# A change to a kernel

A Trainium2 kernel in raw Bass. Each change is traced through the code before it is run; then its result is given, and at the end why.

## The inputs

From the reference program:

~~~python
D_MODEL = 1024
BATCH = 1
SEQ = 512
DEPTH = 1
DEC_BATCH = 1
DEC_SEQ = 64
PAST_LEN = 512
CHUNK = 64
Q_BLOCK = 128
RMS_EPS = 1e-6
SUBLN_EPS = 1e-5
ROPE_THETA = 10000.0
DA_HEADS = 8
DA_DK = 64
DA_DV = 2 * DA_DK
DA_QK_WIDTH = DA_HEADS * 2 * DA_DK
DA_V_WIDTH = DA_HEADS * DA_DV
RG_WIDTH = D_MODEL
RG_BLOCKS = 16
RG_BW = RG_WIDTH // RG_BLOCKS
RG_C = 8.0
CONV_W = 4
N_BRANCH = 2
IN_COLS = 2 * DA_QK_WIDTH + DA_V_WIDTH + 2 * RG_WIDTH + N_BRANCH * D_MODEL
SPLIT_AT = (DA_QK_WIDTH, 2 * DA_QK_WIDTH, 2 * DA_QK_WIDTH + DA_V_WIDTH,
            2 * DA_QK_WIDTH + DA_V_WIDTH + RG_WIDTH, 2 * DA_QK_WIDTH + DA_V_WIDTH + 2 * RG_WIDTH)
MEM_LEN = 256
CA_HEADS = 4
CA_DH = D_MODEL // CA_HEADS
PK_HEADS = 8
PK_DQ = 256
PK_DHALF = PK_DQ // 2
PK_NKEYS = 128
PK_EXPERTS = PK_NKEYS * PK_NKEYS
PK_TOPK = 16
PEER_BLOCK = 256
kernel_name = "hybrid_diffattn_rglru_peer_stream_step"
~~~

The reference program's inputs, by name, type and shape:

~~~text
x_prompt: float32 [1, 512, 1024]
x_sample: float32 [1, 64, 1024]
cache_attn_k: float32 [1, 1, 512, 16, 64]
cache_attn_v: float32 [1, 1, 512, 8, 128]
cache_mem_k: float32 [1, 1, 256, 4, 256]
cache_mem_v: float32 [1, 1, 256, 4, 256]
state_conv: float32 [1, 1, 3, 1024]
state_rglru: float32 [1, 1, 1024]
mem_prompt: float32 [1, 256, 1024]
g_mix: float32 [1, 1024]
w_in: float32 [1, 1024, 7168]
lam_q1: float32 [1, 64]
lam_k1: float32 [1, 64]
lam_q2: float32 [1, 64]
lam_k2: float32 [1, 64]
g_subln: float32 [1, 128]
conv_w: float32 [1, 4, 1024]
conv_b: float32 [1, 1024]
rg_wa: float32 [1, 16, 64, 64]
rg_ba: float32 [1, 1024]
rg_wx: float32 [1, 16, 64, 64]
rg_bx: float32 [1, 1024]
rg_lambda: float32 [1, 1024]
w_out: float32 [1, 1024, 1024]
g_cross: float32 [1, 1024]
g_mem: float32 [1, 1024]
w_cq: float32 [1, 1024, 1024]
w_ck: float32 [1, 1024, 1024]
w_cv: float32 [1, 1024, 1024]
w_co: float32 [1, 1024, 1024]
g_ffn: float32 [1, 1024]
w_pq: float32 [1, 1024, 2048]
pk_keys1: float32 [1, 8, 128, 128]
pk_keys2: float32 [1, 8, 128, 128]
peer_u: float32 [1, 16384, 1024]
peer_v: float32 [1, 16384, 1024]
g_final: float32 [1024]
~~~

## The kernel

This version passes the check below. Parts that the changes do not touch are left out, as marked.

~~~python
import math
import concourse.bass as bass
import numpy as np
from concourse import mybir
F32 = mybir.dt.float32
F32R = mybir.dt.float32r
U32 = mybir.dt.uint32
ALU = mybir.AluOpType
ACT = mybir.ActivationFunctionType
AX = mybir.AxisListType.X
P = 128
D = 1024
KT = D // P
# ... lines 14 to 25 left out
PK_HEADS, NKEYS, TOPK = 8, 128, 16
# ... lines 27 to 29 left out
BANK = 512
BANKS = 8
# ... lines 32 to 41 left out
GROUPS = NKEYS // EG
TB = 32
DENSE = 3
TD = DENSE * P
TBN = TD // TB
SLOTS = PK_HEADS * TOPK
STEPS4 = SLOTS // 2
STEPS = STEPS4 + SLOTS
# ... lines 50 to 69 stand in the diff
    def __init__(self, eng, sem):
        self.eng, self.sem, self.n, self.i, self.per = eng, sem, 0, None, 0
    def done(self, ins):
        self.n += 1
        ins.then_inc(self.sem, 1)
        self.eng.wait_ge(self.sem, self.n if self.i is None else self.i * self.per + self.n)
# ... lines 76 to 80 left out
class Turns:
    def __init__(self):
        self.n, self.i, self.per = 0, None, 0
    def take(self):
        bank, value = self.n % BANKS, self.n // BANKS + 1
        self.n += 1
        return bank, value if self.i is None else self.i * (self.per // BANKS) + value
# ... lines 88 to 92 left out
def projection_turns(turns):
    first = [turns.take() for _ in range(TILES)]
# ... lines 95 to 99 left out
    while len(turning) < TILES:
# ... lines 101 to 116 left out
def encoder_layer(nc: bass.Bass, block, a: dict, o: dict):
    base = (nc.sbuf_base + 31) // 32 * 32
    cursor = [base]
    def put(name, shape, dt=F32, at=None):
        size = int(np.prod(shape[1:])) * 4
        where = cursor[0] if at is None else at
        t = nc.alloc_sbuf_tensor_at(name, shape, dt, offset=where)
# ... lines 124 to 134 left out
    ident = put("ident", [P, P])
    gain_at = cursor[0]
    gain = put("gain", [P, D])
# ... lines 138 to 140 left out
    class Region:
        def __init__(self, start=arena):
            self.at = start
        def put(self, name, shape, dt=F32):
            size = (int(np.prod(shape[1:])) * 4 + 31) // 32 * 32
            t = nc.alloc_sbuf_tensor_at(name, shape, dt, offset=self.at)
# ... lines 147 to 149 left out
    at = 0
# ... lines 151 to 179 left out
    vtok = r.put("vtok", [P, TILES, D])
# ... lines 181 to 196 left out
    osb = r.put("osb", [P, D])
# ... lines 198 to 203 left out
    probs = [nc.alloc_sbuf_tensor_at("probs0", [P, 2, NT], F32, offset=prob_at), r.put("probs1", [P, 2, NT])]
    assert r.at <= vtok_at + (TILES - 1) * D * 4
# ... lines 206 to 208 left out
    mvt = r.put("mvt", [P, 2, MT, D])
    cp = r.put("cp", [P, 2, D])
    cpT = r.put("cpT", [P, D])
# ... lines 212 to 223 left out
    full_work = rank_work(r, "f", PK_HEADS)
    assert r.at <= wL_at
    r = Region()
    hot1 = r.put("hot1", [P, 2, 8, NKEYS])
    hot2 = r.put("hot2", [P, 2, 8, NKEYS])
# ... lines 229 to 232 left out
    after_xn = after_xres + 2 * D * 4
    r = Region(after_xn)
    pqT = r.put("pqT", [P, 2, 4, NT])
    keys = r.put("keys", [P, 2 * PK_HEADS, NKEYS])
    ssb4_at = r.at
    r = Region(after_xn)
    ring = r.put("ring", [P, RING, 2 * D])
    dots = r.put("dots", [P, STEPS])
    acted = r.put("acted", [P, STEPS])
    coef = r.put("coef", [P, STEPS])
    gates_of = r.put("gates_of", [P, STEPS])
    place_of = r.put("place_of", [P, STEPS], U32)
    assert r.at >= ssb4_at + 8192
    yg_at = r.at
    yg = r.put("yg", [P, 2, D])
    ge = r.put("ge", [P, GE_RING, TD])
    iota = r.put("iota", [P, NKEYS])
    fold = r.put("fold", [P, NS_TOK])
    chosen_at = r.at
# ... lines 252 to 258 stand in the diff
    uH = nc.alloc_sbuf_tensor_at("uH", [P, U_RING, KT, P], F32R, offset=wH_at)
    uL = nc.alloc_sbuf_tensor_at("uL", [P, U_RING, KT, P], F32R, offset=wL_at)
    vraw = nc.alloc_sbuf_tensor_at("vraw", [P, V_RING, D], F32, offset=wH_at + half_slots)
    ssb = [nc.alloc_sbuf_tensor_at(f"ssb{i}", [P, 2 * PK_HEADS, NKEYS], F32, offset=at)
           for i, at in enumerate([yg_at, *ssb_at, wL_at + half_slots, ssb4_at])]
    cst = [nc.alloc_sbuf_tensor_at(f"cst{s}", [P, NKEYS, TB], F32, offset=at + half_slots)
# ... lines 265 to 267 left out
    gf = r.put("gf", [P, GF_RING, TD])
    assert r.at <= raw_at
    x2b = [nc.alloc_sbuf_tensor_at(f"x2b{i}", [P, D], F32, offset=at) for i, at in
# ... lines 271 to 276 stand in the diff
    r_d = nc.dram_tensor("r_scratch", (KT, P, NT), F32).ap()
    x2_d = nc.dram_tensor("x2_scratch", (NT, D), F32).ap()
    ge_d = nc.dram_tensor("ge_scratch", (NKEYS, P, TD), F32).ap()
    ss_d = nc.dram_tensor("ss_scratch", (P, 2 * PK_HEADS, NKEYS), F32).ap()
    c_d = nc.dram_tensor("c_scratch", (TBN, P, NKEYS, TB), F32).ap()
    S = nc.alloc_semaphore
    raw_in = [S(f"raw_in{j}") for j in range(2)]
    high_done = S("high_done")
    w_ready = S("w_ready")
    w_free = S("w_free")
    filled = [S(f"filled{b}") for b in range(BANKS)]
    emptied = [S(f"emptied{b}") for b in range(BANKS)]
    ve_step = S("ve_step")
    names = """const_in gain_in gain_used memx_in x_in ssq_clear ssq_ready var_ready std_ready xn_ready acth_done
        out_done lamp_in sp_neg sp_exp sp_one sp_ln lam_sums lam_exp lam_ready conv_done gate_ready m_ready
        root_ready yrec_ready rot_ready rope_in sc_ready nm_ready p_ready a_ready t_ready aT_ready pv_done
        osb_ready ovar_ready ostd_ready on_ready yt_ready merged mh_done ml_done sat_in turned_used mask_in mem_in
        cs_ready cm_ready ce_ready cn_ready ct_ready cpT_ready co_ready ch_done cl_done res_ready x2_store
# ... lines 295 to 301 stand in the diff
     osb_ready, ovar_ready, ostd_ready, on_ready, yt_ready, merged, mh_done, ml_done, sat_in, turned_used, mask_in, mem_in,
     cs_ready, cm_ready, ce_ready, cn_ready, ct_ready, cpT_ready, co_ready, ch_done, cl_done, res_ready, x2_store,
# ... lines 304 to 310 stand in the diff
    sa_store = [S(f"sa_store{j}") for j in range(2)]
    r_store = [S(f"r_store{j}") for j in range(2)]
    k_store = [S(f"k_store{j}") for j in range(2)]
    c_store = [S(f"c_store{j}") for j in range(2)]
    c_in = [S(f"c_in{j}") for j in range(CG_RING)]
    ge_store = [S(f"ge_store{j}") for j in range(GE_RING)]
    ge_in = [S(f"ge_in{j}") for j in range(GE_RING)]
    u_in = [S(f"u_in{j}") for j in range(U_RING)]
    v_in = [S(f"v_in{j}") for j in range(V_RING)]
    gather_in = [S(f"gather_in{j}") for j in range(RING)]
    ss_store = [S(f"ss_store{j}") for j in range(2)]
    y_store = [S(f"y_store{j}") for j in range(2)]
# ... lines 323 to 328 left out
    def halves(b):
        return ps[:, b * BANK:(b + 2) * BANK].rearrange("p (c n) -> p c n", n=BANK)[:, :, 0:HALF]
    @block.sync
    def _(sp):
# ... lines 333 to 338 left out
        for n in range(NKEYS):
# ... lines 340 to 354 left out
        for q in range(V_RING):
            sp.wait_ge(ge_store[q], 16 * NKEYS // GE_RING)
# ... lines 357 to 360 left out
        for q in range(NKEYS - V_RING):
# ... lines 362 to 367 left out
    def _(pool):
        with pool.Fori(0, PRE_CHUNKS // 2) as i:
            for s in range(4):
# ... lines 371 to 375 left out
                pool.sem_inc(taken_up, 1)
# ... lines 377 to 388 left out
        def gather(s):
            if s >= RING:
                pool.wait_ge(acc_done, s - RING + 1)
            if s == STEPS4:
                pool.wait_ge(tile3_ready, 1)
            pool.indirect_dma_start(out=ring[:, s % RING, :], out_offset=None, in_=a["uv"],
                                    in_offset=bass.IndirectOffsetOnAxis(ap=place_of[:, s:s + 1], axis=0))\
                .then_inc(gather_in[s % RING], 16)
        def two_halves(out, of):
            for half in range(2):
                pool.dma_start(out[half * NS_TOK:(half + 1) * NS_TOK, 0:STEPS4],
                               of[0:NS_TOK, half * STEPS4:(half + 1) * STEPS4]).then_inc(picks_in, 16)
        issued = 0
        for n in range(NKEYS):
            low(n)
            if n == PICKS_AT:
                pool.wait_ge(picks_ready, 1)
                two_halves(place_of, eu)
            if n == PICKS_AT + 1:
                pool.wait_ge(ssb_ready, N_PQ * TILES)
                pool.wait_ge(picks_in, 32)
                for s in range(RING):
                    gather(s)
                issued = RING
# ... lines 413 to 419 stand in the diff
            gather(s)
    @block.tensor
    def _(pe):
# ... lines 423 to 443 left out
        def chunk(slot, groups, after=None):
# ... lines 445 to 459 left out
        def feature_chunk(slot, n_tok, n_parts, after=None):
            def make(blk, part):
# ... lines 462 to 466 left out
                return (lambda b: bank(b, n_tok)), terms
            chunk(slot, [make(blk, part) for blk in range(4) for part in range(n_parts)], after)
        def token_group(slot, i, rows, t0):
# ... lines 470 to 473 left out
            return (lambda b: bank(b, CHUNK, rows)), terms
# ... lines 475 to 477 left out
        def turn_tile(i, first, rows):
            pe.wait_ge(xn_ready, first + i + 1)
            for half in range(2):
                b, value = turns.take()
                pe.wait_ge(emptied[b], value)
                for k in range(4):
                    src = xn[0:rows[i], (first + i) % 2, (half * 4 + k) * P:(half * 4 + k + 1) * P]
                    mm = pe.transpose(ps[:, b * BANK + k * rows[i]:b * BANK + (k + 1) * rows[i]], src,
                                      ident[0:rows[i], 0:rows[i]])
# ... lines 487 to 663 left out
        def cross_scores(i):
# ... lines 665 to 667 left out
            for h in range(CA_HEADS):
                out = ps[0:rows, 2 * (i % 2) * BANK + h * MEM:2 * (i % 2) * BANK + (h + 1) * MEM]
                mm = fill(out, [(qcT[:, 2 * h + k, T0[i]:T0[i] + rows], mkT[:, src, 2 * h + k, :]) for k in range(2)])
            mm.then_inc(cs_ready, 1)
        def cross_rest(i):
# ... lines 673 to 676 left out
            for m in range(2 * CA_HEADS):
                b = 4 + m // 4
                mm = pe.transpose(ps[:, b * BANK + (m % 4) * rows:b * BANK + (m % 4 + 1) * rows],
                                  cp[0:rows, i % 2, m * P:(m + 1) * P], ident[0:rows, 0:rows])
# ... lines 681 to 686 left out
            for blk in range(KT):
                h = blk // 2
                out = ps[:, (6 + blk // 4) * BANK + (blk % 4) * rows:(6 + blk // 4) * BANK + (blk % 4 + 1) * rows]
# ... lines 690 to 700 left out
        def scores_of(c):
# ... lines 702 to 705 left out
            for i in SCORED:
                b, value = turns.take()
                pe.wait_ge(emptied[b], value)
                for s in range(4):
                    mm = pe.matmul(ps[0:ROWS[i], b * BANK + s * P:b * BANK + (s + 1) * P],
# ... lines 711 to 719 left out
        def up(n, between):
# ... lines 721 to 724 left out
            for k in range(KT):
                h, l = uH[:, n % U_RING, k, :], uL[:, n % U_RING, k, :]
                for w, (lhs, rhs) in enumerate(((h, actH[:, k, 0:TD]), (h, actL[:, k, 0:TD]), (l, actH[:, k, 0:TD]))):
                    mm = pe.matmul(bank(b, TD), lhs, rhs, start=k == 0 and w == 0, stop=k == KT - 1 and w == 2)
                if k == KT // 2 - 1:
                    between(2 * n)
            mm.then_inc(u_done, 1)
            between(2 * n + 1)
        def turn_choices():
# ... lines 734 to 749 stand in the diff
        def gates_behind(h):
            if h == 2 * TURN_AT + 1:
                turn_choices()
            if h == 2 * HOT_AT - 1:
                pe.wait_ge(chT_copied, DENSE)
            for g in range(HOTS):
                if hot_place(g) == h:
                    c_tokens(g)
        for n in range(NKEYS):
            up(n, gates_behind)
        def down(q):
# ... lines 761 to 766 stand in the diff
                                   start=q == 0, stop=q == NKEYS - 1)
            mm.then_inc(d_done, 1)
        pe.wait_ge(c_copied, 2 * HOTS)
        for q in range(NKEYS):
            down(q)
        pe.wait_ge(acc_done, STEPS)
        pe.wait_ge(fold_ready, 1)
        pe.wait_ge(ge_ready, NKEYS)
        for half in range(2):
            mm = pe.matmul(bank(6 + half, CHUNK, NS_TOK), fold[:, :], yg[:, 0, half * CHUNK:(half + 1) * CHUNK],
# ... lines 777 to 779 left out
    def _(act):
# ... lines 781 to 785 left out
        def skip(n):
            for _ in range(n):
# ... lines 788 to 792 left out
        act.dma_start(ident[:, :], a["ident"]).then_inc(const_in, 16)
# ... lines 794 to 813 left out
        def high_tile(i, pair):
                for half, (b, value) in enumerate(pair):
                    act.wait_ge(filled[b], value)
                    act.activation(actH[:, half * 4:half * 4 + 4, T0[i]:T0[i] + ROWS[i]],
                                   bank(b, 4 * ROWS[i]).rearrange("p (k t) -> p k t", k=4), ACT.Copy)\
# ... lines 819 to 828 left out
        for q in range(N_CK * 4):
            b, value = wait_filled()
            act.activation(mk_sb[:, q, :], bank(b, MEM), ACT.Copy).then_inc(emptied[b], 1)
            act.wait_ge(emptied[b], value + 1)
        act.dma_start(o["mkT"].rearrange("(k p) m -> p k m", p=P), mk_sb[:, :, :]).then_inc(out_done, 16)
        for c in range(N_CV):
            for i in range(MT):
                b, value = wait_filled()
                act.activation(mv_sb[:, i, c * CHUNK:(c + 1) * CHUNK], bank(b), ACT.Copy).then_inc(emptied[b], 1)
# ... lines 838 to 846 left out
        def projections(j, s, first=False, j_old=None, stored=None):
            if not first:
                act.wait_ge(conv_done, j_old + 1)
            for part in range(2):
                b, _ = wait_filled()
                if part == 0:
                    act.activation(rxp[:, s, 3:3 + HALF], bank(b, HALF), ACT.Copy).then_inc(emptied[b], 1)
                else:
                    act.activation(rxp[:, s, 3 + HALF:3 + NP_TOK], bank(b, NP_TOK - HALF), ACT.Copy)
                    act.activation(rxp[:, s, SEG + 3:XPW], ps[:, b * BANK + NP_TOK - HALF:b * BANK + HALF],
                                   ACT.Copy).then_inc(emptied[b], 1)
# ... lines 858 to 860 left out
            for dst, func in ((gel, ACT.Gelu), (sgr, ACT.Sigmoid), (sga, ACT.Sigmoid)):
                if dst is sga and not first:
                    act.wait_ge(sa_store[s], stored)
                for part in range(2):
                    b, value = wait_filled()
                    act.activation(dst[:, s, part * HALF:(part + 1) * HALF], bank(b, HALF), func).then_inc(emptied[b], 1)
# ... lines 867 to 905 left out
        def turned(u):
# ... lines 907 to 914 left out
            b, _ = wait_filled()
# ... lines 916 to 919 left out
        for u, (kind, c, i) in enumerate(TUNITS):
            b, value = turns.take()
            if kind == "v":
                act.wait_ge(filled[b], value)
                act.activation(vtok[0:ROWS[i], i, c * CHUNK:(c + 1) * CHUNK], bank(b, CHUNK, ROWS[i]),
                               ACT.Copy).then_inc(emptied[b], 1)
# ... lines 926 to 969 left out
        def copy_turned(u):
# ... lines 971 to 976 left out
            if i < TILES - 1:
                n = P * (i + 1)
                act.activation(aT[:, u % 2, 0:n], bank(b, n), ACT.Copy).then_inc(aT_ready, 1)
            else:
                n = (PAST // P) * rows
                act.activation(aT[:, u % 2, 0:n], bank(b, n), ACT.Copy)
                act.activation(aT[0:rows, u % 2, n:n + rows], ps[0:rows, b * BANK + n:b * BANK + n + rows],
                               ACT.Copy).then_inc(aT_ready, 1)
        def copy_outputs(i):
            rows = ROWS[i]
            act.wait_ge(pv_done, HEADS * (i + 1))
            act.activation(osb[0:rows, :], ps[0:rows, 6 * BANK:8 * BANK], ACT.Copy).then_inc(osb_ready, 1)
# ... lines 989 to 992 left out
        def merged_high(i):
            act.wait_ge(merged, i + 1)
            act.activation(actH[:, :, T0[i]:T0[i] + ROWS[i]], sat[:, :, 0:ROWS[i]], ACT.Copy).then_inc(mh_done, 1)
# ... lines 996 to 1028 left out
        def norm_behind(variances):
            _, second, turning = projection_turns(turns)
# ... lines 1031 to 1052 left out
        for q in range(N_CQ * 4):
            for part in range(2):
                b, _ = wait_filled()
                act.activation(qcT[:, q, part * HALF:(part + 1) * HALF], bank(b, HALF), ACT.Copy,
                               scale=CA_DH ** -0.5).then_inc(emptied[b], 1)
        def cross_exps(i):
# ... lines 1059 to 1062 left out
            for h in range(CA_HEADS):
                c = 4 * (i % 2) + h
                at = 2 * (i % 2) * BANK + h * MEM
                ins = act.activation(cp[0:rows, i % 2, h * MEM:(h + 1) * MEM], ps[0:rows, at:at + MEM],
# ... lines 1067 to 1069 left out
        for i in range(TILES):
# ... lines 1071 to 1074 left out
            for m in range(2):
                ins = act.activation(cpT[:, m * 4 * rows:(m + 1) * 4 * rows], bank(4 + m, 4 * rows), ACT.Copy)
# ... lines 1077 to 1080 left out
            for m in range(2):
                act.activation(actH[:, 4 * m:4 * m + 4, T0[i]:T0[i] + rows],
                               bank(6 + m, 4 * rows).rearrange("p (k t) -> p k t", k=4), ACT.Copy).then_inc(ch_done, 1)
# ... lines 1084 to 1089 left out
        act.dma_start(iota[:, :], a["iota"]).then_inc(iota_in, 16)
# ... lines 1091 to 1093 left out
        def copy_scores(c):
            for i in SCORED:
                b, _ = wait_filled()
                four = slice(4 * c, 4 * c + 4)
                if i == DENSE:
# ... lines 1099 to 1103 left out
                act.activation(dst, bank(b, CHUNK, ROWS[i]).rearrange("p (s n) -> p s n", s=4), ACT.Copy)\
                   .then_inc(emptied[b], 1)
                act.wait_ge(emptied[b], _ + 1)
                act.sem_inc(ssb_ready, 1)
                if i == DENSE:
                    act.dma_start(ss_d[:, four, :], stage[:, c % 2]).then_inc(ss_store[c % 2], 16)
        for c in range(N_PQ):
            for q in range(4):
                for part in range(2):
                    b, _ = wait_filled()
                    act.activation(pqT[:, c % 2, q, part * HALF:(part + 1) * HALF], bank(b, HALF), ACT.Copy)\
# ... lines 1115 to 1117 left out
        def high(n):
# ... lines 1119 to 1121 left out
            else:
                act.wait_ge(w_free, 4 + 2 * (PRE_CHUNKS - 1))
            act.activation(uH[:, n % U_RING].rearrange("p k n -> p (k n)"), uraw[:, n % U_RING, :], ACT.Copy)\
               .then_inc(hi_done, 1)
        for n in range(2):
            high(n)
        copy_scores(N_PQ - 1)
        high(2)
        for j in range(2):
            act.wait_ge(ss_store[j], 16 * N_PQ // 2)
        act.dma_start(ssb[DENSE][:, :, :], ss_d).then_inc(ss_in, 16)
        def gelu(n):
            act.wait_ge(u_done, n + 1)
            if n >= GE_RING:
                act.wait_ge(ge_store[n % GE_RING], 16 * (n // GE_RING))
            act.activation(ge[:, n % GE_RING, :], bank(6 + n % 2, TD), ACT.Gelu).then_inc(ge_ready, 1)
            act.wait_ge(ge_ready, n + 1)
            act.dma_start(ge_d[n], ge[:, n % GE_RING, :]).then_inc(ge_store[n % GE_RING], 16)
        def exps(n, g):
            act.wait_ge(gexp_in, n)
# ... lines 1142 to 1150 stand in the diff
            s = tb % 2
            if g % 4 == 0 and tb >= 2:
                act.wait_ge(c_store[s], 16 * (tb // 2))
            for half in range(2):
# ... lines 1155 to 1161 stand in the diff
        def coefficient(s):
            act.wait_ge(dot_ready, s + 1)
            act.activation(acted[:, s:s + 1], dots[:, s:s + 1], ACT.Gelu).then_inc(acted_ready, 1)
            act.wait_ge(acted_ready, s + 1)
            if s == 0:
                act.wait_ge(picks_in, 64)
            if s == STEPS4:
                act.wait_ge(gates_ready, 3)
            act.activation(coef[:, s:s + 1], acted[:, s:s + 1], ACT.Copy, scale=gates_of[:, s:s + 1])\
               .then_inc(coef_ready, 1)
        for n in range(NKEYS):
            if n + 3 < NKEYS:
                high(n + 3)
# ... lines 1175 to 1184 stand in the diff
                exps(1, chosen[0:NS_TOK, DENSE, 2, :])
            if n == EXPD_AT:
                exps(1 + DENSE, chosen[:, 0:DENSE, 2, :])
            if n == TURN_AT:
# ... lines 1189 to 1197 stand in the diff
                act.wait_ge(u_done, NKEYS)
                for i in range(TILES):
                    act.dma_start(x2b[i][0:ROWS[i], :], x2_d[T0[i]:T0[i] + ROWS[i], :]).then_inc(x2_in, 16)
                act.dma_start(gain[:, :], a["gains"][4]).then_inc(gain_in, 16)
        for j, i in enumerate(LAST):
# ... lines 1203 to 1210 left out
            act.wait_ge(y_ready, j + 1)
# ... lines 1212 to 1215 left out
    def _(ve):
        turns = Turns()
        step = Steps(ve, ve_step)
# ... lines 1219 to 1222 left out
        def skip(n):
            for _ in range(n):
# ... lines 1225 to 1227 left out
        def normalise(n_tiles, src, n):
# ... lines 1229 to 1234 left out
            ve.tensor_scalar(rstd, sm["ssq"][:, 0:n_tiles], 1.0 / D, RMS_EPS, ALU.mult, ALU.add).then_inc(var_ready, 1)
# ... lines 1236 to 1254 left out
        def low_parts(tile, i, take):
            for half, (b, value) in enumerate(take):
                ve.wait_ge(acth_done, 2 * tile + half + 1)
                cut = (slice(None), slice(half * 4, half * 4 + 4), slice(T0[i], T0[i] + ROWS[i]))
                ve.tensor_tensor(actL[cut], bank(b, 4 * ROWS[i]).rearrange("p (k t) -> p k t", k=4),
# ... lines 1260 to 1268 left out
        ve.tensor_scalar(one, exp_, 1.0, None, ALU.add).then_inc(sp_one, 1)
# ... lines 1270 to 1272 left out
        step.done(ve.tensor_reduce(lamt[:, 0:1], lamp[:, 0:DK], AX, ALU.add))
        ve.tensor_reduce(lamt[:, 1:2], lamp[:, 2 * DK:3 * DK], AX, ALU.add).then_inc(lam_sums, 1)
        ve.wait_ge(sp_ln, 1)
        step.done(ve.tensor_scalar(mag, one, -1.0, None, ALU.add))
# ... lines 1277 to 1351 left out
        for u, (kind, c, i) in enumerate(TUNITS):
# ... lines 1353 to 1358 left out
            if kind != "v":
# ... lines 1360 to 1380 left out
                ve.tensor_tensor(rot[0:rows, r, :], rot1[0:rows, :], rot2[0:rows, :], ALU.add).then_inc(rot_ready, 1)
# ... lines 1382 to 1397 left out
        def combine(u):
# ... lines 1399 to 1411 left out
            ve.scalar_tensor_tensor(p1, p1, rz[:, 0:1], p2, ALU.mult, ALU.add).then_inc(a_ready, 1)
# ... lines 1413 to 1421 left out
        def merge(i):
# ... lines 1423 to 1436 left out
            ve.tensor_tensor(sat[:, :, 0:rows], sat[:, :, 0:rows], rt[:, :, 0:rows], ALU.add).then_inc(merged, 1)
# ... lines 1438 to 1456 left out
        def project_and_norm(n, variances):
# ... lines 1458 to 1461 left out
            for c, groups in enumerate((first, second)):
                for i, (b, value) in enumerate(groups):
# ... lines 1464 to 1466 left out
                    ve.tensor_tensor(part, part, bank(b, CHUNK, rows), ALU.add).then_inc(emptied[b], 1)
# ... lines 1468 to 1472 left out
                    ve.tensor_scalar(rstd, sm["ssq"][0:rows, i:i + 1], 1.0 / D, RMS_EPS, ALU.mult, ALU.add)\
# ... lines 1474 to 1487 left out
        def cross_maxima(i):
# ... lines 1489 to 1491 left out
            rows, at = ROWS[i], 2 * (i % 2) * BANK
            ve.tensor_reduce(sm["nmax"][0:rows, 4 * (i % 2):4 * (i % 2) + 4],
                             ps[0:rows, at:at + 2 * BANK].rearrange("p (h n) -> p h n", h=CA_HEADS), AX, ALU.max,
                             negate=True).then_inc(cm_ready, 1)
        def cross_low(i):
            rows = ROWS[i]
            for m in range(2):
                ve.wait_ge(ch_done, 2 * i + m + 1)
                cut = (slice(None), slice(4 * m, 4 * m + 4), slice(T0[i], T0[i] + rows))
                ve.tensor_tensor(actL[cut], bank(6 + m, 4 * rows).rearrange("p (k t) -> p k t", k=4),
                                 actH[cut].bitcast(F32), ALU.subtract).then_inc(cl_done, 1)
        cross_maxima(0)
        for i in range(TILES):
# ... lines 1505 to 1511 left out
            ve.tensor_tensor(heads, heads, rz.unsqueeze(2).broadcast_to([rows, CA_HEADS, MEM]), ALU.mult)\
# ... lines 1513 to 1520 left out
        def best_of(n, values, best_values, best_places, rows):
# ... lines 1522 to 1530 left out
            for s in range(n):
                ins = ve.max(best_values[0:rows, s, 8:16], values[0:rows, s, :])
            step.done(ins)
# ... lines 1534 to 1546 stand in the diff
        def accumulate(s):
# ... lines 1548 to 1561 stand in the diff
        def rank(i, first, n, work, between):
            rows, at = ROWS[i], min(i, DENSE)
            pick, top, topi, topf, best, besti, bestf = work
            mine = slice(first * TOPK, (first + n) * TOPK)
# ... lines 1566 to 1571 left out
            for grid, xs, ys in ((sums[0:rows, :, 0:WIDE * TOPK], slice(0, WIDE), slice(0, TOPK)),
                                 (sums[0:rows, :, WIDE * TOPK:GRID], slice(WIDE, TOPK), slice(0, NARROW))):
                shape = [rows, n, xs.stop - xs.start, ys.stop]
                ins = ve.tensor_tensor(grid.rearrange("p h (x y) -> p h x y", y=ys.stop),
                                       pairs[:, :, 0, xs].unsqueeze(3).broadcast_to(shape),
                                       pairs[:, :, 1, ys].unsqueeze(2).broadcast_to(shape), ALU.add)
# ... lines 1578 to 1586 left out
            ve.tensor_scalar(whole, p, 1.0 / TOPK, -0.5 * (TOPK - 1) / TOPK, ALU.mult, ALU.add)
            step.done(ve.tensor_scalar(other, p, 1.0 / NARROW, -0.5 * (NARROW - 1) / NARROW, ALU.mult, ALU.add))
            ve.tensor_scalar(whole, whole, ROUND, None, ALU.add)
            step.done(ve.tensor_scalar(other, other, ROUND, None, ALU.add))
            ve.tensor_scalar(whole, whole, -ROUND, None, ALU.add)
            step.done(ve.tensor_scalar(other, other, -ROUND, float(WIDE - WIDE * TOPK // NARROW), ALU.add, ALU.add))
            step.done(ve.tensor_tensor(whole, whole, other, ALU.max))
            ve.scalar_tensor_tensor(place, whole, -float(TOPK), p, ALU.mult, ALU.add)
            step.done(ve.scalar_tensor_tensor(other, whole, -float(NARROW), p, ALU.mult, ALU.add))
            step.done(ve.scalar_tensor_tensor(place, other, -float(WIDE * TOPK - WIDE * NARROW), place, ALU.add, ALU.max))
            if i == DENSE:
                ve.wait_ge(picks_in, 64)
            g = chosen[0:rows, at, 2, mine].rearrange("p (h t) -> p h t", t=TOPK)
            ins = ve.tensor_tensor(g, best[0:rows], best[0:rows, :, 0:1].broadcast_to([rows, n, TOPK]), ALU.subtract)
            if first + n == PK_HEADS:
# ... lines 1602 to 1607 left out
            for half in range(2):
                step.done(ve.tensor_tensor(flat, bestf[0:rows, half].rearrange("p h t -> p (h t)").unsqueeze(2)
                                           .broadcast_to(long), iota16[0:rows, :].unsqueeze(1).broadcast_to(long),
                                           ALU.is_equal))
                step.done(ve.tensor_tensor(hit, hit, indices[:, :, half].unsqueeze(2).broadcast_to(cube), ALU.mult))
                step.done(ve.tensor_reduce(chosen[0:rows, at, half, mine], flat, AX, ALU.add))
                between()
            between()
        def expert_places(i, out):
            rows = ROWS[i]
            first, second = (chosen[0:rows, DENSE, half, :] for half in range(2))
            step.done(ve.scalar_tensor_tensor(first, first, float(NKEYS), second, ALU.mult, ALU.add))
            step.done(ve.tensor_copy(out, first))
        def normalise_gates(i, rows, out):
            g = chosen[0:rows, i, 2, :].rearrange("p (h t) -> p h t", t=TOPK)
            total = sm["pk"][0:rows, 8:16]
            step.done(ve.tensor_reduce(total, g, AX, ALU.add))
            step.done(ve.reciprocal(total, total))
            step.done(ve.tensor_tensor(out.rearrange("p (h t) -> p h t", t=TOPK), g,
                                       total.unsqueeze(2).broadcast_to([rows, PK_HEADS, TOPK]), ALU.mult))
        ve.wait_ge(iota_in, 16)
        def rank_pair(i, c):
            ve.wait_ge(ssb_ready, c * TILES + SCORED.index(i) + 1)
            rank(i, 2 * c, 2, pair_work, nothing)
        for i, c in ((4, 0), (0, 0), (4, 1), (0, 1), (4, 2), (4, 3)):
            rank_pair(i, c)
        expert_places(4, eu[0:NS_TOK, :])
        ve.sem_inc(picks_ready, 1)
        for c in (2, 3):
            rank_pair(0, c)
# ... lines 1638 to 1665 stand in the diff
                normalise_gates(DENSE, P, gates_of[:, STEPS4:STEPS])
                ve.sem_inc(gates_ready, 2)
            if g >= 2:
# ... lines 1669 to 1680 stand in the diff
            g = q // EG
            ve.wait_ge(ge_in[q % GE_RING], 16 * (q // GE_RING + 1))
            if q % EG == 0:
                ve.wait_ge(c_in[g % CG_RING], 16 * (g // CG_RING + 1))
            if q >= GF_RING:
                ve.wait_ge(d_done, q - GF_RING + 1)
# ... lines 1687 to 1697 stand in the diff
        def add_residual(j):
            i = LAST[j]
            rows = ROWS[i]
            if i == 3:
                part = yg[:, 1, :]
            elif i == 4:
                ve.wait_ge(folded, 1)
                part = ps[0:rows, 6 * BANK:8 * BANK]
            else:
                ve.wait_ge(d_done, NKEYS)
                part = ps[:, 2 * i * BANK:(2 * i + 2) * BANK]
            ve.tensor_tensor(x2b[i][0:rows, :], x2b[i][0:rows, :], part, ALU.add).then_inc(res_ready, 1)
        add_residual(0)
        for j, i in enumerate(LAST):
# ... lines 1712 to 1716 left out
            ve.tensor_scalar(rstd, sm["ssq"][0:rows, i:i + 1], 1.0 / D, RMS_EPS, ALU.mult, ALU.add)\
# ... lines 1718 to 1720 left out
            ve.scalar_tensor_tensor(yout[0:rows, j % 2, :], x2b[i][0:rows, :], rstd, gain[0:rows, :],
                                    ALU.mult, ALU.mult).then_inc(y_ready, 1)
INPUTS = ["wts", "wu", "wv", "uv", "ident", "x", "mem", "gains", "par", "lamp", "gsub", "ropec", "ropes", "ropen", "mask", "ckT", "cv",
          "cmkT", "cmv", "keysT", "iota"]
OUTPUTS = {"y": (NT, D), "k": (NT, D), "v": (NT, D), "mkT": (D, MEM), "mv": (MEM, D), "cstate": (P, KT, 6),
           "hstate": (P, KT, 2)}
def layout(p):
    p = {name: np.asarray(value) for name, value in p.items()}
    f32 = np.float32
    def pieces(w):
        n = w.shape[1] // CHUNK
        return w.reshape(2, 4, P, n, CHUNK).transpose(3, 0, 2, 1, 4).reshape(2 * n, P, PIECE)
    w_in = p["w_in"][0]
    q, k, v, rx, rg, ga, gr = (w_in[:, c * D:(c + 1) * D] for c in range(7))
    recurrent = np.concatenate([w[:, j * P:(j + 1) * P] for j in range(N_RG) for w in (rx, rg, gr, ga)], axis=1)
    u, v_rows = p["peer_u"][0], p["peer_v"][0]
    wu = u.reshape(NKEYS, NKEYS, KT, P).transpose(1, 3, 2, 0).reshape(NKEYS, P, D)
    wv = v_rows.reshape(NKEYS, NKEYS, D).transpose(1, 0, 2)
# ... lines 1739 to 1741 left out
    def columns(x):
        return np.moveaxis(x.reshape(x.shape[:-1] + (KT, P)), (-2, -1), (0, 1))
    par = np.zeros((KT, P, PAR_N), f32)
    for at, w in ((0, p["rg_wa"][0]), (P, p["rg_wx"][0])):
# ... lines 1746 to 1748 left out
    for at, name in ((PAR_CB, "conv_b"), (PAR_BA, "rg_ba"), (PAR_BX, "rg_bx")):
# ... lines 1750 to 1753 left out
    lamp = np.concatenate([np.broadcast_to(lams, (P, 4 * DK)), p["rg_lambda"][0].reshape(KT, P).T], axis=1)
# ... lines 1755 to 1763 left out
    keys = np.stack([p["pk_keys1"][0], p["pk_keys2"][0]], axis=1).reshape(2 * PK_HEADS, NKEYS, P)
    arrays = {
        "wts": wts, "wu": wu, "wv": wv, "uv": np.concatenate([u, v_rows], axis=1), "ident": np.eye(P, dtype=f32),
        "x": np.concatenate([p["x_prompt"][0], p["x_sample"][0]]), "mem": p["mem_prompt"][0],
        "gains": np.broadcast_to(gains[:, None, :], (5, P, D)), "par": par, "lamp": lamp,
        "gsub": p["g_subln"][0][:, None], **rope, "mask": mask,
        "ckT": p["cache_attn_k"][0, 0].reshape(PAST, HEADS, P).transpose(1, 2, 0),
        "cv": p["cache_attn_v"][0, 0].reshape(PAST // P, P, D).transpose(1, 0, 2),
        "cmkT": p["cache_mem_k"][0, 0].reshape(MEM, D).T, "cmv": p["cache_mem_v"][0, 0].reshape(MEM, D),
        "keysT": keys.transpose(2, 0, 1), "iota": np.broadcast_to(np.arange(P, dtype=f32), (P, P)),
# ... lines 1774 to 1795 left out
~~~

## The check

Each version is built for the chip and then run in the instruction-level simulator with its race detector on. The run must end, and the outputs must be finite and agree with the reference within bounds. A version can fail by a data race, a semaphore race, a deadlock, NaN or inf, wrong values, a read of memory that it has not written, or a refusal by the build. The simulator fills memory that was never written with NaN and refuses most reads of bytes that still belong to an earlier tile. The race detector takes semaphore waits and drains, with what follows from them, as order. Queue order serves between TensorE's matmuls and transposes, except in the row-tile case below; on another engine it does not order a compute instruction's write after an earlier compute instruction's read, whatever the distance. It also counts as data races, when nothing orders them, two engines on one PSUM bank and 32-partition quadrant, reads included; two matmuls from different row tiles of one tiling mode into one bank and quadrant; and two Pool instructions in which different Q7 cores both read or both write the same 16 partitions, the cores being counted from each operand's start partition. A wait on an engine's compute instruction covers its earlier compute instructions. Most reads of SBUF or PSUM bytes last written under another tensor's name are refused, padding included.

## Change 1, to the kernel above

~~~diff
--- before.py
+++ after.py
@@ -50,20 +50,15 @@
 RING = 4
 U_RING = V_RING = GE_RING = GF_RING = CG_RING = 4
 HOTS = TD // 8
-PICKS_AT, GATES_AT, EXP4_AT, EXPD_AT, TURN_AT, EXP3_AT, HOT_AT, HOT_TO = 5, 13, 5, 54, 60, 78, 75, 127
-RANK_STEPS = 8
-RANKED = 3 * RANK_STEPS
-EARLY_STEPS = 64
+PICKS_AT, GATES_AT, EXP4_AT, EXPD_AT, TURN_AT, EXP3_AT, HOT_AT, HOT_TO = 5, 16, 5, 42, 48, 56, 54, 127
+EARLY_STEPS = STEPS4
+LAG = 2
 WIDE, NARROW = 4, 4
 GRID = WIDE * TOPK + (TOPK - WIDE) * NARROW
 def hot_place(g):
     return 2 * HOT_AT + g * 2 * (HOT_TO - HOT_AT) // HOTS
 def hot_of_step(s):
-    return (s - RANKED) * HOTS // (EARLY_STEPS - RANKED)
-def step_place(s):
-    if s < RANKED:
-        return 12 + int(2.5 * (s + 1))
-    return hot_place(hot_of_step(s)) // 2 if s < EARLY_STEPS else 2 * NKEYS
+    return s * HOTS // EARLY_STEPS
 NEG = -3.0e38
 ROUND = 1.5 * 2.0 ** 23
 class Steps:
@@ -252,7 +247,7 @@
     chosen = r.put("chosen", [P, DENSE + 1, 3, SLOTS])
     eu = r.put("eu", [P, SLOTS], U32)
     assert r.at <= nc.sbuf_usable_end, r.at
-    chosenT = nc.alloc_sbuf_tensor_at("chosenT", [P, 3, TD], F32, offset=chosen_at)
+    chosenT = nc.alloc_sbuf_tensor_at("chosenT", [P, 2, TD], F32, offset=chosen_at)
     iota16 = iota[:, 0:TOPK]
     stage = nc.alloc_sbuf_tensor_at("stage", [P, 2, 4, NKEYS], F32, offset=gain_at)
     uraw = nc.alloc_sbuf_tensor_at("uraw", [P, U_RING, D], F32, offset=raw_at)
@@ -271,6 +266,10 @@
            enumerate([wH_at + i * D * 4 for i in range(4)] + [wL_at])]
     yout = nc.alloc_sbuf_tensor_at("yout", [P, 2, D], F32, offset=wL_at + D * 4)
     ps = nc.alloc_psum_tensor("ps", [P, BANKS * BANK], F32)
+    iota_ps = ps[:, 3 * BANK + TD:4 * BANK]
+    gates_ps = ps[:, 3 * BANK:3 * BANK + TD]
+    yg4 = ps[:, 4 * BANK:6 * BANK]
+    C_BANKS = 3
     def bank(b, n=BANK, rows=P):
         return ps[0:rows, b * BANK:b * BANK + n]
     sa_d = nc.dram_tensor("sa_scratch", (KT, P, NT), F32).ap()
@@ -295,7 +294,7 @@
         keys_in iota_in ssb_ready gexp_in gexp_out chosen_ready chT_ready chT_copied
         hot_ready c_filled c_copied u_done ge_ready gf_ready d_done hi_done lo_done rows_in picks_ready picks_in
         dot_ready acted_ready coef_ready acc_done gates_ready tile3_ready fold_ready folded
-        x2_in y_ready taken_up ss_in""".split()
+        x2_in y_ready taken_up ss_in iota_copied yg4_copied""".split()
     (const_in, gain_in, gain_used, memx_in, x_in, ssq_clear, ssq_ready, var_ready, std_ready, xn_ready, acth_done,
      out_done, lamp_in, sp_neg, sp_exp, sp_one, sp_ln, lam_sums, lam_exp, lam_ready, conv_done, gate_ready, m_ready,
      root_ready, yrec_ready, rot_ready, rope_in, sc_ready, nm_ready, p_ready, a_ready, t_ready, aT_ready, pv_done,
@@ -304,7 +303,7 @@
      keys_in, iota_in, ssb_ready, gexp_in, gexp_out, chosen_ready, chT_ready, chT_copied,
      hot_ready, c_filled, c_copied, u_done, ge_ready, gf_ready, d_done, hi_done, lo_done, rows_in, picks_ready, picks_in,
      dot_ready, acted_ready, coef_ready, acc_done, gates_ready, tile3_ready, fold_ready, folded,
-     x2_in, y_ready, taken_up, ss_in) = [S(name) for name in names]
+     x2_in, y_ready, taken_up, ss_in, iota_copied, yg4_copied) = [S(name) for name in names]
     ck_in = [S(f"ck_in{j}") for j in range(2)]
     cv_in = [S(f"cv_in{j}") for j in range(2)]
     par_in = [S(f"par_in{j}") for j in range(2)]
@@ -413,7 +412,7 @@
             if n == GATES_AT:
                 pool.wait_ge(gates_ready, 1)
                 two_halves(gates_of, chosen[:, DENSE, 2, :])
-            while issued >= RING and step_place(issued - RING) + 4 <= n:
+            while RING <= issued < EARLY_STEPS and hot_place(hot_of_step(issued - LAG)) // 2 + 4 <= n:
                 gather(issued)
                 issued += 1
         for s in range(issued, STEPS):
@@ -734,16 +733,17 @@
             pe.wait_ge(chosen_ready, 1)
             for i in range(DENSE):
                 for s in range(3):
-                    mm = pe.transpose(ps[:, i * BANK + s * P:i * BANK + (s + 1) * P], chosen[:, i, s, :], ident[:, :])
+                    at = i * BANK + s * P if s < 2 else 3 * BANK + i * P
+                    mm = pe.transpose(ps[:, at:at + P], chosen[:, i, s, :], ident[:, :])
                 mm.then_inc(chT_ready, 1)
         def c_tokens(g):
             pe.wait_ge(hot_ready, g + 1)
             for half in range(2):
                 q = 2 * g + half
-                if q >= 4:
-                    pe.wait_ge(c_copied, q - 3)
+                if q >= C_BANKS:
+                    pe.wait_ge(c_copied, q - C_BANKS + 1)
                 for t in range(4):
-                    at = (q % 4) * BANK + t * P
+                    at = (q % C_BANKS) * BANK + t * P
                     mm = pe.matmul(ps[:, at:at + P], hot1[:, g % 2, 4 * half + t, :], hot2[:, g % 2, 4 * half + t, :],
                                    start=True, stop=True)
                 mm.then_inc(c_filled, 1)
@@ -761,6 +761,8 @@
             pe.wait_ge(gf_ready, q + 1)
             pe.wait_ge(v_in[q % V_RING], 16 * (q // V_RING + 1))
             for i in range(DENSE):
+                if q == 0 and i == DENSE - 1:
+                    pe.wait_ge(yg4_copied, 1)
                 for half in range(2):
                     mm = pe.matmul(bank(2 * i + half), gf[:, q % GF_RING, i * P:(i + 1) * P],
                                    vraw[:, q % V_RING, half * CHUNK:(half + 1) * CHUNK],
@@ -1142,9 +1144,11 @@
             act.activation(g, g, ACT.Exp).then_inc(gexp_out, 1)
         def copy_choices():
             act.wait_ge(chT_ready, DENSE)
+            act.wait_ge(iota_in, 16)
+            act.activation(iota_ps, iota[:, :], ACT.Copy).then_inc(iota_copied, 1)
             for i in range(DENSE):
                 act.activation(chosenT[:, :, i * P:(i + 1) * P],
-                               ps[:, i * BANK:i * BANK + 3 * P].rearrange("p (s t) -> p s t", s=3),
+                               ps[:, i * BANK:i * BANK + 2 * P].rearrange("p (s t) -> p s t", s=2),
                                ACT.Copy).then_inc(chT_copied, 1)
         def copy_gates(g):
             tb, at = g // 4, 8 * (g % 4)
@@ -1155,7 +1159,7 @@
                 q = 2 * g + half
                 act.wait_ge(c_filled, q + 1)
                 act.activation(cst[s][:, :, at + 4 * half:at + 4 * half + 4],
-                               bank(q % 4).rearrange("p (t e) -> p e t", t=4), ACT.Copy).then_inc(c_copied, 1)
+                               bank(q % C_BANKS).rearrange("p (t e) -> p e t", t=4), ACT.Copy).then_inc(c_copied, 1)
             if g % 4 == 3:
                 act.wait_ge(c_copied, 2 * g + 2)
                 act.dma_start(c_d[tb], cst[s][:, :, :]).then_inc(c_store[s], 16)
@@ -1175,10 +1179,10 @@
             for h in (2 * n, 2 * n + 1):
                 for g in range(HOTS):
                     if hot_place(g) == h:
+                        for s in range(EARLY_STEPS):
+                            if hot_of_step(s) == g - 1:
+                                coefficient(s)
                         copy_gates(g)
-                        for s in range(RANKED, EARLY_STEPS):
-                            if hot_of_step(s) == g:
-                                coefficient(s)
                 if h % 2 == 0:
                     gelu(n)
             if n == EXP4_AT:
@@ -1189,9 +1193,11 @@
                 copy_choices()
             if n == EXP3_AT:
                 exps(2 + DENSE, chosen[:, DENSE, 2, :])
-            for s in range(RANKED):
-                if step_place(s) + 1 == n:
-                    coefficient(s)
+        for s in range(EARLY_STEPS):
+            if hot_of_step(s) == HOTS - 1:
+                coefficient(s)
+        act.wait_ge(acc_done, EARLY_STEPS)
+        act.activation(yg[:, 0, :], yg4, ACT.Copy).then_inc(yg4_copied, 1)
         for s in range(EARLY_STEPS, STEPS):
             coefficient(s)
             if s == EARLY_STEPS:
@@ -1534,13 +1540,11 @@
             for s in range(n):
                 ins = ve.max_index(best_places[0:rows, s, 8:16], best_values[0:rows, s, 8:16], values[0:rows, s, :])
             step.done(ins)
-        def row_of(s):
-            return (0, 0) if s < STEPS4 else (1, 1)
         def dot(s):
             ve.wait_ge(gather_in[s % RING], 16 * (s // RING + 1))
             if s == 0:
                 ve.wait_ge(rows_in, 16)
-            x_at, _ = row_of(s)
+            x_at = 0 if s < STEPS4 else 1
             row = ring[:, s % RING, 0:D]
             ve.scalar_tensor_tensor(row, row, 1.0, xn[:, x_at, :], ALU.mult, ALU.mult, accum_out=dots[:, s:s + 1])\
               .then_inc(dot_ready, 1)
@@ -1548,14 +1552,16 @@
             ve.wait_ge(coef_ready, s + 1)
             if s:
                 ve.wait_ge(acc_done, s)
-            _, y_at = row_of(s)
-            ve.scalar_tensor_tensor(yg[:, y_at, :], ring[:, s % RING, D:2 * D], coef[:, s:s + 1], yg[:, y_at, :],
-                                    ALU.mult, ALU.add).then_inc(acc_done, 1)
+            y = yg4 if s < STEPS4 else yg[:, 1, :]
+            ve.scalar_tensor_tensor(y, ring[:, s % RING, D:2 * D], coef[:, s:s + 1], y, ALU.mult, ALU.add)\
+              .then_inc(acc_done, 1)
         steps = [0]
         def gathered():
-            dot(steps[0])
-            if steps[0]:
-                accumulate(steps[0] - 1)
+            s = steps[0]
+            if s < STEPS:
+                dot(s)
+            if s >= LAG:
+                accumulate(s - LAG)
             steps[0] += 1
         def nothing():
             pass
@@ -1638,28 +1644,29 @@
         ve.wait_ge(gexp_out, 1)
         normalise_gates(DENSE, NS_TOK, chosen[0:NS_TOK, DENSE, 2, :])
         ve.sem_inc(gates_ready, 1)
-        step.done(ve.memset(yg[:, :, :], 0.0))
+        ve.memset(yg4, 0.0)
+        step.done(ve.memset(yg[:, 1, :], 0.0))
         step.done(ve.tensor_tensor(fold[:, :], ident[:, 0:NS_TOK], ident[:, NS_TOK:P], ALU.add))
         ve.sem_inc(fold_ready, 1)
         ve.wait_ge(ssb_ready, N_PQ * TILES)
         for i in range(1, DENSE):
-            rank(i, 0, PK_HEADS, full_work, gathered)
+            rank(i, 0, PK_HEADS, full_work, nothing)
         def dense_gates():
             ve.wait_ge(gexp_out, 2)
             for i in range(DENSE):
                 normalise_gates(i, P, chosen[:, i, 2, :])
             ve.sem_inc(chosen_ready, 1)
         turn = [0]
-        def gathered_and_gates():
+        def gates_at_first():
             if turn[0] == 0:
                 dense_gates()
             turn[0] += 1
-            gathered()
         ve.wait_ge(ss_in, 16)
-        rank(DENSE, 0, PK_HEADS, full_work, gathered_and_gates)
+        rank(DENSE, 0, PK_HEADS, full_work, gates_at_first)
         expert_places(3, place_of[:, STEPS4:STEPS])
         ve.sem_inc(tile3_ready, 1)
         ve.wait_ge(chT_copied, DENSE)
+        ve.wait_ge(iota_copied, 1)
         for g in range(HOTS):
             if g == HOTS // 4:
                 ve.wait_ge(gexp_out, 3)
@@ -1669,12 +1676,12 @@
                 ve.wait_ge(c_filled, 2 * (g - 1))
             shape = [P, 8, NKEYS]
             now = slice(8 * g, 8 * g + 8)
-            ve.tensor_tensor(hot1[:, g % 2], iota[:, :].unsqueeze(1).broadcast_to(shape),
+            ve.tensor_tensor(hot1[:, g % 2], iota_ps.unsqueeze(1).broadcast_to(shape),
                              chosenT[:, 0, now].unsqueeze(2).broadcast_to(shape), ALU.is_equal)
-            step.done(ve.tensor_tensor(hot2[:, g % 2], iota[:, :].unsqueeze(1).broadcast_to(shape),
+            step.done(ve.tensor_tensor(hot2[:, g % 2], iota_ps.unsqueeze(1).broadcast_to(shape),
                                        chosenT[:, 1, now].unsqueeze(2).broadcast_to(shape), ALU.is_equal))
             ve.tensor_tensor(hot2[:, g % 2], hot2[:, g % 2],
-                             chosenT[:, 2, now].unsqueeze(2).broadcast_to(shape), ALU.mult).then_inc(hot_ready, 1)
+                             gates_ps[:, now].unsqueeze(2).broadcast_to(shape), ALU.mult).then_inc(hot_ready, 1)
             while steps[0] < EARLY_STEPS and hot_of_step(steps[0]) <= g:
                 gathered()
         def weigh(q):
@@ -1687,11 +1694,19 @@
             ve.tensor_tensor(gf[:, q % GF_RING, :].rearrange("p (b t) -> p b t", t=TB),
                              ge[:, q % GE_RING, :].rearrange("p (b t) -> p b t", t=TB), cgs[g % CG_RING][:, :, q % EG, :],
                              ALU.mult).then_inc(gf_ready, 1)
+        while steps[0] < EARLY_STEPS + LAG:
+            accumulate(steps[0] - LAG)
+            steps[0] += 1
+        steps[0] = EARLY_STEPS
         for q in range(NKEYS):
             weigh(q)
             if steps[0] < STEPS:
-                gathered()
-        accumulate(STEPS - 1)
+                dot(steps[0])
+            if steps[0] >= EARLY_STEPS + LAG:
+                accumulate(steps[0] - LAG)
+            steps[0] += 1
+        for s in range(steps[0] - LAG, STEPS):
+            accumulate(s)
         ve.wait_ge(gain_in, 16 * 5)
         ve.wait_ge(x2_in, 16 * TILES)
         ve.wait_ge(acc_done, STEPS)
~~~

### Trace

1. Hunks in order.
 - Constants: PICKS_AT to HOT_TO re-timed, EARLY_STEPS = STEPS4 = 64, LAG = 2, RANKED and step_place gone.
 - chosenT shrinks to [P,2,TD].
 - PSUM names: gates_ps is bank 3 columns 0-383, iota_ps is bank 3 columns 384-511, yg4 is banks 4-5, C_BANKS = 3.
 - Semaphores iota_copied and yg4_copied added to the list and the unpacking.
 - Pool's gather condition.
 - PE: turn_choices targets, c_tokens ring of 3, yg4_copied wait in down.
 - ACT: copy_choices, copy_gates ring, coefficient placement, final yg4 copy to yg[:,0].
 - Vector: accumulate into yg4, lag of 2, memset split, rank callbacks, hot operands from PSUM, tail loops.

2. Constants by hand. HOTS = 384//8 = 48. hot_of_step(s) = 3s//4: s = 0,1 give 0; s=2 gives 1; s=3 gives 2; s=62 gives 46; s=63 gives 47. hot_place(g) = 108 + g*146//48: 108, 111, 114, ..., 250 for g=47, below 256. Every step has a hot tile and every tile a place in the loop.

3. Are banks 4-5 free when `ve.memset(yg4, 0.0)` runs? It stands before `ve.wait_ge(ssb_ready, N_PQ * TILES)`, so score tiles might still rotate through all eight banks. Above it stands `ve.wait_ge(gexp_out, 1)`. ACT issues that exp at n == EXP4_AT = 5, after `copy_scores(N_PQ - 1)` in program order, and a wait on an engine's compute instruction covers its earlier compute instructions. Those copies themselves waited for PE. Upward matmuls are read by gelu in banks 6 + n % 2. The memset therefore follows the last earlier reader.

4. Bank 3. Before turn_choices PE waits chosen_ready, which follows gexp_out 2 and so the score copies. It transposes slots 0,1 to bank i columns 0-255 and slot 2 to bank 3 column i*128, up to 384. ACT waits chT_ready 3, then writes columns 384-511 from iota after `act.wait_ge(iota_in, 16)`. PE has finished there, so the shared bank has no collision. Vector waits chT_copied 3 and iota_copied 1, both behind chT_ready, before reading. c_tokens uses q % 3, never bank 3. PE next writes bank 3 in down(0), which waits gf_ready 1; Vector raises it after all hot reads. Bank 3 is closed at both ends.

5. chosenT covers floats 0-767 of chosen, tiles 0 and 1. The copy reads 2*P columns as s=2, matching the shape. ACT writes after chT_ready, hence after PE's reads. rank(DENSE) writes tile 3 at floats 1152-1535, which are disjoint. Gates now come from gates_ps, width 384, sliced 8g to 8g+8, ending at 384. Layout [slot, token] is the same as before.

6. Operand legality. hot1 and hot2 each have one PSUM input (iota_ps) and one SBUF; the multiplication has hot2 in SBUF and gates_ps in PSUM. accumulate has ring in SBUF, coef as a pointer, yg4 in PSUM, and an fp32 output. The Trainium skill's PSUM page allows a VectorE instruction at most one PSUM tensor input and 4-byte writes; both rules are kept. ACT's two-bank read has the form of osb's `6 * BANK:8 * BANK`.

7. c_tokens ring: q=3 waits c_copied 1, so bank 0's q=0 has been copied; q=95 waits 93, bank 2 with q=92 copied. Before q=0, PE waits chT_copied 3 at h=107, after ACT's choice copies from banks 0-2. ACT reads bank q % 3 likewise.

8. Can the lagged steps deadlock? At hot g, Vector does dot(s), then accumulate(s-2), needing coefficient(s-2). Since 3s//4 falls by at least 1 over two steps, that coefficient belongs to a tile at most g-1, and ACT issues it before copy_gates(g). First trips: g=0 dots 0,1; ACT runs coefficients 0,1 before copy_gates(1); g=1 dots 2 and accumulates 0. Middle: s=32, g=24, accumulate 30 belongs to tile 22. ACT waits only on dots that Vector makes after earlier tiles. PE's c_tokens(g) needs copies of tile g-1's first half, placed about 3 h earlier on ACT. No cycle appears.

9. Pool: gather(s) waits acc_done s-3, made by accumulate(s-4), which Vector runs with dot(s-2). It is issued at n >= hot_place(hot_of_step(s-2))//2 + 4. For s=4: tile 1, 55+4 = 59; for s=63: tile 45, place 244, 122+4 = 126. The low parts for the PE chunk containing that tile are issued four iterations earlier, so Pool's stall cannot starve it. Steps 0-3 are gathered at n=6. The slot is reused only after its accumulate, so LAG fits RING = 4.

10. Re-timed waits. Pool at n=16 waits gates_ready 1, set after the exp at ACT n=5. The exp at n=42 needs ranks of dense tiles, which no longer contain gathers. The turn at 48 needs dense_gates behind that exp. The exp at 56 needs rank(DENSE), which precedes the hot loop; Vector's wait for gexp_out 3 falls at g=12, place 144, n=72. Up to n=56 ACT needs tiles 0 and 1 only. rank(DENSE)'s `picks_in, 64` comes from Pool n=16, independent of it. The order is satisfiable.

11. Tail. steps[0] = 64 after the hot loop; the while accumulates 62 and 63. Coefficient 62 precedes copy_gates(47), 63 follows ACT's loop. ACT then waits acc_done 64 and copies yg4. In the q loop, steps 64 and 65 only dot; q=2 accumulates 64; q=127 dots 191 and accumulates 189; the final range(190,192) does the last two. Each step occurs once. gather(66) waits acc_done 63, already met.

12. yg and PE. down(0) writes banks 0-3, then waits yg4_copied before banks 4-5; ACT's read needs nothing from down. yg[:,0] is fully written under its own name by ACT, yg[:,1] by the memset. ssb[0] shares these bytes, but its Vector reads precede acc_done 64. The fold matmul reads yg[:,0] after PE's own yg4_copied wait.

13. Weighing: no fault found. The riskiest access is the Vector memset and accumulation in banks 4-5; `ve.wait_ge(gexp_out, 1)` closes the front and `pe.wait_ge(yg4_copied, 1)` the back. Left-out waits in up, high and low are not altered. The forecast is that the version passes.

Verdict before the run: it passes the check (chance of passing: 87 in 100).

### Result

The version passed the check. It also gave the right result on a Trainium2 chip.

## Why change 1 passed

A near version failed with a data race:

~~~text
PsumBankConflict: PSUM bank conflict (core 0): Activation WRITE(ps) and the earlier PE WRITE(ps) both use PSUM bank 6, partitions 0-31, and nothing orders them: the earlier instruction is PE instruction #5123 and engine Activation is only synchronized with PE instructions through #5104.
Prior Instruction I-6911 :  PE Matmult out=[dt.float32@ps_set+3072:[[4096, 128], [1, 384]]] in=[dt.float32r@actH_50_set+3456:[[4608, 128], [1, 384]], dt.float32r@uH_140_set+768:[[4096, 128], [1, 128]]] start_tensor_calc=False stop_tensor_calc=False tile_size=(128, 128) tile_position=(0, 0) 
[cut]
~~~

From that version to this one:

~~~diff
--- before.py
+++ after.py
@@ -267,5 +267,5 @@
     yout = nc.alloc_sbuf_tensor_at("yout", [P, 2, D], F32, offset=wL_at + D * 4)
     ps = nc.alloc_psum_tensor("ps", [P, BANKS * BANK], F32)
-    iota_ps = ps[:, 6 * BANK + TD:7 * BANK]
+    iota_ps = ps[:, 3 * BANK + TD:4 * BANK]
     gates_ps = ps[:, 3 * BANK:3 * BANK + TD]
     yg4 = ps[:, 4 * BANK:6 * BANK]
@@ -1129,6 +1129,4 @@
             high(n)
         copy_scores(N_PQ - 1)
-        act.wait_ge(iota_in, 16)
-        act.activation(iota_ps, iota[:, :], ACT.Copy).then_inc(iota_copied, 1)
         high(2)
         for j in range(2):
@@ -1147,4 +1145,6 @@
         def copy_choices():
             act.wait_ge(chT_ready, DENSE)
+            act.wait_ge(iota_in, 16)
+            act.activation(iota_ps, iota[:, :], ACT.Copy).then_inc(iota_copied, 1)
             for i in range(DENSE):
                 act.activation(chosenT[:, :, i * P:(i + 1) * P],
~~~

The riskiest spot is the new operand in PSUM, `iota_ps`: any other engine's access to its bank and quadrants needs order, even in disjoint columns. That rule is stated by the Trainium skill's page on PSUM and by the message.

Here `iota_ps = ps[:, 3 * BANK + TD:4 * BANK]`, and ACT writes it after `act.wait_ge(chT_ready, DENSE)`. PE's last transposes into bank 3 lie behind that count. `c_tokens` then uses `q % C_BANKS`, banks 0 to 2, and the chunk products use 6 and 7. Vector reads bank 3 after `ve.wait_ge(iota_copied, 1)`. PE returns to it in `down(0)`, behind `gf_ready`, which Vector raises after its last one-hot.

The near version put `iota_ps` in bank 6 and wrote it straight after `copy_scores(N_PQ - 1)`, with only `iota_in` waited for. The message names the pair: an Activation write, and a PE Matmult of `actH` and `uH` at `ps_set+3072`, 384 columns. 6 * 512 is 3072, so this is `up` filling its bank through `bank(b, TD)`. The iota columns begin at 384, so no bytes overlap; bank 6 is shared, and ACT was synchronized only through #5104, short of #5123. Moving both the bank and the copy removes the pair. A chip run of the near version: not run.

The trace in hindsight. Step 4 decided it: it placed the iota write behind `chT_ready` 3, kept `c_tokens` out of bank 3, and found PE's return behind `gf_ready`. That is the place the near version got wrong, though step 13 named banks 4-5 as the riskiest access. The recount agrees: places 108 to 250, waits 1 and 93 for q = 3 and 95, gathers at 59 and 126, last accumulations 190 and 191. Step 9 rests partly on the body of `low`, which is left out, and step 13 on left-out lines of `up`. The run settles the doubt about deadlock in the simulator; the separate chip run gave the right result too.

To carry over. When a constant is moved into the spare columns of a PSUM bank, list every engine that touches that bank and quadrant during the constant's life, disjoint columns included, and find the wait that orders the write after the last matmul there and the next matmul after the last read.
